# A change to a kernel

A Trainium2 kernel in raw Bass. Each change is traced through the code before it is run; then its result is given, and at the end why.

## The inputs

From the reference program:

~~~python
D_MODEL = 1024
BATCH = 1
SEQ = 256
DEPTH = 2
N_MIXERS = 2
N_META = 16
N_HEADS = 16
QK_NOPE_DIM = 64
QK_ROPE_DIM = 32
QK_HEAD_DIM = QK_NOPE_DIM + QK_ROPE_DIM
V_HEAD_DIM = 64
Q_LORA_RANK = 384
KV_LORA_RANK = 256
ROPE_THETA = 10000.0
Q_BLOCK = 128
POOL_WINDOWS = (2, 4, 8, 16)
N_POOL_GROUPS = len(POOL_WINDOWS)
POOL_GROUP_DIM = D_MODEL // N_POOL_GROUPS
D_FF = 2816
CONV_WIDTH = 3
NORM_EPS = 1e-6
N_MLA_LAYERS = len(range(0, DEPTH, N_MIXERS))
N_POOL_LAYERS = DEPTH - N_MLA_LAYERS
DEPTH_2 = 1
GLA_HEADS = 4
GLA_DK = 64
GLA_DV = 128
GLA_QK_DIM = GLA_HEADS * GLA_DK
GLA_V_DIM = GLA_HEADS * GLA_DV
GATE_RANK = 16
GATE_NORMALIZER = 16.0
CHUNK = 64
CONV_DIM = 512
IN_SPLITS = (GLA_QK_DIM, GLA_QK_DIM, GLA_V_DIM, GLA_V_DIM, GATE_RANK, CONV_DIM, CONV_DIM, CONV_DIM)
IN_DIM = sum(IN_SPLITS)
MIX_DIM = GLA_V_DIM + CONV_DIM
FFN_HIDDEN = int(math.ceil(8 * D_MODEL / 3 / 256) * 256)
PLE_DIM = 256
_drawn_inputs = setup_inputs
def setup_inputs(seed=0):
    out = dict(first_inputs(seed))
    for name, value in second_inputs(seed + 1).items():
        if name != "x":
            out[name + "_2"] = value
    return out
def setup_inputs(seed=0):
    import zlib
    import numpy as np
    out = dict(_drawn_inputs(seed))
    spreads = {}
    factors = {'ffn_conv_b': 4.541, 'b_gate_2': 7.221, 'gn_g_2': 7.096, 'ln2_g_2': 3.187, 'ln3_g_2': 8.0}
    for name, (base, spread) in spreads.items():
        noise = np.random.default_rng([zlib.crc32(name.encode()), seed]).standard_normal(out[name].shape)
        drawn = base * np.exp(spread * noise) if base else spread * noise
        out[name] = __import__('jax').numpy.asarray(drawn.astype(out[name].dtype))
    for name, factor in factors.items():
        out[name] = (out[name] * factor).astype(out[name].dtype)
    return out
~~~

## The kernel

This version passes the check below. Parts that the changes do not touch are left out, as marked.

~~~python
from contextlib import ExitStack
import numpy as np
import concourse.bass as bass
from concourse import mybir
F32 = mybir.dt.float32
F32R = mybir.dt.float32r
BF16 = mybir.dt.bfloat16
I32 = mybir.dt.int32
ALU = mybir.AluOpType
ACT = mybir.ActivationFunctionType
AX = mybir.AxisListType.X
BY_SQRT = ("c", "post0", "fpost0", "post1", "fpost1", "out")
# ... lines 13 to 17 left out
T1 = META + SEQ
HISTORY = 2
FF = 2816
FC = FF // P
NH, NOPE, ROPE, VD = 16, 64, 32, 64
QR, KVR = 384, 256
# ... lines 24 to 29 stand in the diff
PTOFF = [0, T1, T1 + 176]
SCALE = float(NOPE + ROPE) ** -0.5
EPS = 1e-6
WINDOWS = (2, 4, 8, 16)
GH, GDK, GDV = 4, 64, 128
FAR, DIAGONAL = 7, 8
# ... lines 36 to 50 left out
    at = 0
# ... lines 52 to 61 left out
STREAM = [
    ("dq", 1, 24, 3, "v"), ("dkv", 1, 16, 2, "v"), ("dkr", 1, 16, 2, "v"),
    ("uqn", 1, 24, 8, "a"), ("uqr", 1, 24, 8, "v"), ("uk", 1, 16, 8, "a"), ("uv", 1, 16, 6, "v"),
    ("wo", 4, 16, 2, "a"),
# ... lines 66 to 75 left out
FIRST_UNIT, FIRST_BLOCK, UNITS, BLOCKS = {}, {}, [], []
for _name, _units, _tiles, _blocks, _eng in STREAM:
    FIRST_UNIT[_name], FIRST_BLOCK[_name] = len(UNITS), len(BLOCKS)
    for _u in range(_units):
        _n = len(UNITS)
        for _b in range(_blocks):
            _bank = UV_BANKS[_b] if _name == "uv" else WO_BANKS[_u][_b] if _name == "wo" else (3 * (_n % 2) + _b) % 6
            BLOCKS.append(dict(unit=_n, eng=_eng, bank=_bank,
                               freed=1 + sum(1 for x in BLOCKS if x["eng"] == _eng)))
# ... lines 85 to 103 left out
        self.engine, self.sem, self.marks = engine, sem, marks
# ... lines 105 to 112 left out
    def step(self, name=None):
        self.n += 1
        if name is not None:
            self.marks[name] = (self.engine, self.n, self.label if self.i is not None else None)
        return self.sem, 1
    def now(self):
        return self.sem, self.n if self.i is None else self.i * self.stride + self.n
def program(nc, dram, marks, final):
    ctx = ExitStack()
    with ctx:
        def sb(name, shape, dt=F32, stack=None):
            return (stack or ctx).enter_context(nc.sbuf_tensor(name, shape, dt))
# ... lines 125 to 127 left out
        def done(name, i=None):
            engine, n, loop = marks.get(name, ("scalar", 1, None))
            stride = marks.get(("stride", engine, loop), 1)
            if final and name not in marks:
                raise KeyError(name)
            if isinstance(i, tuple):
                i, n = i[0], n - i[1] * stride
            return step_sems[engine], n if i is None else i * stride + n
        products = sem("products")
        high_parts, low_parts_v, low_parts_g = sem("high_parts"), sem("low_parts_v"), sem("low_parts_g")
        freed = {"v": sem("freed_v"), "a": sem("freed_a")}
# ... lines 139 to 155 left out
        uh = sb("u_high", [P, DC, T1], F32R)
        ul = sb("u_low", [P, DC, T1], F32R)
# ... lines 158 to 172 left out
        Q = sb("q_heads", [96, NH, T1], stack=mla)
        K = sb("k_heads", [96, NH, T1], stack=mla)
        V = sb("v_tokens", [96, 3, D], stack=mla)
# ... lines 176 to 178 left out
        att = ExitStack()
        rope = sb("rope", [P, 2, T1], stack=att)
        ropeR = sb("rope_r", [P, 2, T1], stack=att)
        ra = sb("rope_a", [P, T1], stack=att)
        rb = sb("rope_b", [P, T1], stack=att)
        kr = sb("k_rope", [P, T1], stack=att)
# ... lines 185 to 193 stand in the diff
        att.close()
        pl = ExitStack()
        pz = sb("pool_z", [P, 3, D], stack=pl)
        wm = sb("window_means", [P, 4, WIN], stack=pl)
        pl.close()
        gq = sb("gla_q", [P, 512])
# ... lines 200 to 212 left out
        bank = [ctx.enter_context(nc.psum_tensor(f"bank{b}", [P, 512], F32)) for b in range(8)]
# ... lines 214 to 226 left out
        def _(sp):
            sp.dma_start(par[:, 0:DC], dram["par"][:, 0:DC]).then_inc(gains_in, 16)
            for p, cols in enumerate(first_pieces()):
# ... lines 230 to 241 left out
            for name, units, tiles, _, _ in STREAM:
                n0, cols, src = FIRST_UNIT[name], tiles * P, dram["w_" + name]
                if units < 8:
                    for u in range(units):
# ... lines 246 to 250 left out
                        sp.dma_start(raw[n % 2][:, 0:cols], src[u, :, :]).then_inc(loaded[n % 2], 16)
# ... lines 252 to 260 left out
                        if n == 1:
                            for dst, src_ in ((ident[:, :], dram["ident"]), (par[:, DC:NPAR], dram["par"][:, DC:NPAR]),
                                              (rope[:, :, :], dram["rope"]), (cmask[:, :], dram["cmask"])):
                                sp.dma_start(dst, src_).then_inc(tables_in, 16)
                else:
                    apart = 4 if not pool_share(n0 + 2) else 2 if not pool_share(n0 - 1) else 0
                    for u in range(apart):
                        slot_free(n0 + u, pool_share(n0 + u - 2))
                        sp.dma_start(raw[(n0 + u) % 2][:, 0:cols], src[u, :, :]).then_inc(loaded[(n0 + u) % 2], 16)
# ... lines 270 to 275 left out
                if name == "down0":
                    sp.wait_ge(*done("att out 7 low"))
# ... lines 278 to 304 left out
        def _(pe):
# ... lines 306 to 312 left out
            def bank_free(b, i=None, stride=0):
                before = BLOCKS[b]["before"]
                if before is not None:
                    x = BLOCKS[before]
                    pe.wait_ge(freed[x["eng"]], x["freed"] if i is None else i * stride + x["freed"])
# ... lines 318 to 323 left out
            def unit(n, T, xs, chunk_ready=None, middle=None, i=None, order=None, first_low=None, between={}):
                U = UNITS[n]
                nb, kc = U["blocks"], U["tiles"] // U["blocks"]
                if first_low is not None:
                    pe.wait_ge(*done(first_low))
                elif n > 0:
                    parts_ready(n, i)
                for b in range(nb):
                    bank_free(U["first"] + b, i, 2 * nb)
                for at, k in enumerate(order or range(kc)):
                    high_ready, low_ready = chunk_ready if isinstance(chunk_ready, tuple) else (chunk_ready, None)
                    if high_ready is not None:
                        high_ready(k)
                    if middle is not None and at == kc // 2:
                        middle()
                    if first_low is not None and k * nb * P == first_half(n):
                        parts_ready(n)
                    if at in between:
                        between[at]()
                    out = [bank[BLOCKS[U["first"] + b]["bank"]][:, 0:T] for b in range(nb)]
                    if low_ready is not None:
                        for b in range(nb):
                            hi, lo = weights(n, k * nb + b)
                            nc.tensor.matmul(out[b], hi, xs[0][:, k, 0:T], start=at == 0, stop=False)
                            nc.tensor.matmul(out[b], lo, xs[0][:, k, 0:T], start=False, stop=False)
                        low_ready(k)
                    for b in range(nb):
                        hi, lo = weights(n, k * nb + b)
                        if low_ready is not None:
                            last = nc.tensor.matmul(out[b], hi, xs[1][:, k, 0:T], start=False, stop=at == kc - 1)
                        else:
                            last = three(out[b], hi, lo, xs[0][:, k, 0:T], xs[1][:, k, 0:T], at == 0, at == kc - 1)
                        if at == kc - 1:
                            last.then_inc(products, 1)
            def blocks_in_turn(n, T, operands, kc, first_low=None, first=0, middle=None):
                U = UNITS[n]
# ... lines 360 to 401 left out
            def norm_rows(name, outs, first=0, signal=None):
                pe.wait_ge(*done(f"{name} inverse"))
# ... lines 404 to 413 left out
                    nc.tensor.matmul(bank[BLOCKS[b]["bank"]][:, 0:T1], wh[n % 2][:, 0:P], wh[n % 2][:, 0:T1],
                                     start=True, stop=True)
# ... lines 416 to 422 left out
                    nc.tensor.matmul(bank[BLOCKS[b]["bank"]][:, 0:P], ones[:, :], ones[:, :], start=True, stop=True)
# ... lines 424 to 446 left out
            def ffn_down(l, T):
# ... lines 448 to 458 left out
                if l < 2:
                    name, n = f"fpost{l}", -(-T // P)
                    unit(n0 + DC - 2, T, (xh, xl))
                    unit(n0 + DC - 1, T, (xh, xl), None,
# ... lines 463 to 476 left out
            unit(n, T1, (uh, ul), piece_ready)
            norm_sums("a0", f"a0 acc {DC - 2}", squares(0, T1), True)
            unit(n + 1, T1, (uh, ul), None, lambda: norm_rows("a0", token_rows(R_BANK, T1)))
            def latent_sums():
                sums = bank[NORM_BANK]
                nc.tensor.matmul(sums[:, 0:6], eps_w[:, :], ones[:, 0:6], start=True, stop=False, skip_group_check=True)
                for j, what, at in ((0, OVER_Q, 0), (QC, OVER_KV, 3)):
                    pe.wait_ge(*done(f"latent squares {j}"))
                    for i, (t0, nt_) in enumerate(TT):
# ... lines 486 to 489 left out
            unit(n + 2, T1, (uh, ul),
                 between={3: latent_sums, 4: lambda: norm_rows("c", token_rows(R_BANK, T1)),
                          6: lambda: norm_rows("c", token_rows(NORM_BANK, T1, P), 3, "c rows of kv")})
            for k in range(QC):
                u_ready("c")(k)
            blocks_in_turn(FIRST_UNIT["uqn"], T1, lambda b, k: (uh[:, k, :], ul[:, k, :]), QC, "uqn first low", 4)
            blocks_in_turn(FIRST_UNIT["uqr"], T1, lambda b, k: (uh[:, k, :], ul[:, k, :]), QC)
            for k in range(QC, QC + KC):
                u_ready("c")(k)
            blocks_in_turn(FIRST_UNIT["uk"], T1, lambda b, k: (uh[:, QC + k, :], ul[:, QC + k, :]), KC)
            def token_values(i):
                n = FIRST_UNIT["uv"]
# ... lines 502 to 507 stand in the diff
                    toks = slice(q0, q0 + nq)
                    nc.tensor.matmul(out, uh[:, QC + k, toks], wh[n % 2][:, at], start=k == 0, stop=False)
                    nc.tensor.matmul(out, uh[:, QC + k, toks], wl[n % 2][:, at], start=False, stop=False)
                    last = nc.tensor.matmul(out, ul[:, QC + k, toks], wh[n % 2][:, at],
                                            start=False, stop=k == KC - 1)
# ... lines 513 to 525 stand in the diff
                                            skip_group_check=True)
                last.then_inc(*S.step(f"scores {g}"))
# ... lines 528 to 533 stand in the diff
                    for half in range(2):
                        g = 2 * pair + half
                        last = nc.tensor.matmul(bank[6 + pair % 2][64 * half:64 * half + 64, k0:T1],
                                                V[0:nk, c, g * VD:(g + 1) * VD],
                                                PT[0:nk, half, PTOFF[c]:PTOFF[c] + T1 - k0],
                                                start=c == 0, stop=c == 2)
                        if c == 2:
# ... lines 541 to 546 stand in the diff
                at = (0, 96, 288)
                for out, t, c in ((bank[4][0:96, 0:96], 0, 0), (bank[4][0:96, 96:192], 1, 0),
# ... lines 549 to 555 stand in the diff
            pe.wait_ge(tables_in, 64)
            pe.wait_ge(*done("bf16 mask"))
            parts_ready(FIRST_UNIT["uv"])
            token_values(0)
            head_scores(0)
            token_values(1)
            head_scores(1)
            token_values(2)
# ... lines 564 to 577 stand in the diff
                        last = three(bank[BLOCKS[UNITS[n]["first"] + b]["bank"]][:, 0:T1], hi, lo,
                                     uh[:, k, 0:T1], ul[:, k, 0:T1], k == 0, k == DC - 1)
                        if k == DC - 1:
                            last.then_inc(products, 1)
# ... lines 582 to 600 stand in the diff
            last_sums("post0", len(TT))
            keep_busy(FIRST_UNIT["up0"], 4)
            norm_rows("post0", token_rows(R_BANK, T1))
            keep_busy(FIRST_UNIT["up0"], 11)
            ffn_up(0, T1, "f0")
            ffn_down(0, T1)
# ... lines 607 to 611 left out
            for half in range(2):
                for t, (t0, nt_) in enumerate(TT):
                    b = first + half * len(TT) + t
                    bank_free(b)
                    for g in range(2 * half, 2 * half + 2):
                        out = bank[BLOCKS[b]["bank"]][0:nt_, (g % 2) * 256:(g % 2) * 256 + 256]
                        high_ready, low_ready = high_then_low("a1")
                        for k in range(2):
# ... lines 620 to 622 left out
                            nc.tensor.matmul(out, uh[:, 2 * g + k, toks], wh[n % 2][:, at], start=k == 0, stop=False)
                            nc.tensor.matmul(out, uh[:, 2 * g + k, toks], wl[n % 2][:, at], start=False, stop=False)
                            if t == 0:
                                low_ready(2 * g + k)
                            last = nc.tensor.matmul(out, ul[:, 2 * g + k, toks], wh[n % 2][:, at],
# ... lines 628 to 632 left out
            for c in range(DC):
                half, g = c // 4, c // 2
                pe.wait_ge(freed["a"], BLOCKS[first + half * len(TT) + len(TT) - 1]["freed"])
                b = first + 2 * len(TT) + c
                bank_free(b)
                for t, (t0, nt_) in enumerate(TT):
                    last = nc.tensor.matmul(bank[BLOCKS[b]["bank"]][:, t0:T1], pz[0:nt_, t, c * P:(c + 1) * P],
                                            wm[0:nt_, g, WIN_AT[t]:WIN_AT[t] + T1 - t0],
                                            start=t == 0, stop=t == len(TT) - 1)
# ... lines 642 to 650 left out
            def level(l):
                if l == DIAGONAL:
                    pe.wait_ge(freed["v"], BLOCKS[FIRST_BLOCK["gin_k"] + 1]["freed"])
# ... lines 654 to 678 left out
            pe.wait_ge(freed["v"], BLOCKS[FIRST_BLOCK["gin_a"]]["freed"])
# ... lines 680 to 697 left out
            def gla_out():
                pe.wait_ge(*done(f"level {LEVEL_ORDER[8]} kept 1"))
                pe.wait_ge(freed["a"], BLOCKS[FIRST_BLOCK["gin_v"] + 3]["freed"])
# ... lines 701 to 757 left out
        def _(act):
            S = Steps("scalar", step_sems["scalar"], marks)
            def high(n, i=None, first=None, middle=None):
# ... lines 761 to 767 left out
                if first:
                    nc.scalar.activation(wh[n % 2][:, 0:split], raw[n % 2][:, 0:split], ACT.Copy).then_inc(*S.step(first))
                if middle:
                    middle()
                nc.scalar.activation(wh[n % 2][:, split:cols], raw[n % 2][:, split:cols], ACT.Copy).then_inc(high_parts, 1)
            def block_done(b, i=None, stride=0):
                act.wait_ge(products, b + 1 if i is None else i * stride + (b + 1))
            def square(name, c, src, T, sem_and_1, k=None, i=None):
                if name in SQUARES_IN_M:
                    nc.scalar.activation(m[:, c, 0:T], src, ACT.Square).then_inc(*sem_and_1)
# ... lines 778 to 786 left out
                nc.scalar.activation(sq[:, (c if k is None else k) % 2, 0:T], src, ACT.Square).then_inc(*sem_and_1)
# ... lines 788 to 790 left out
            def load_table(func):
                nc.scalar.activation(warm[:, :], ident[:, 0:1], func).then_inc(*S.step())
# ... lines 793 to 799 left out
            def post(name, c, n, b, gain, k=None, i=None, stride=0, scale=None):
                T = SEQ if name == "fpost1" else T1
                src = bank[BLOCKS[b]["bank"]][:, 0:T]
# ... lines 803 to 811 left out
                nc.scalar.activation(m[:, c, 0:T], src, ACT.Copy,
                                     scale=gain if scale is not None else pcol(gain, c)).then_inc(freed["a"], 1)
            def ffn_up(l, T, conv, skip=0):
                n0, b0 = FIRST_UNIT[f"up{l}"], FIRST_BLOCK[f"up{l}"]
                def x_high(turn_, j):
                    k, i = turn_
                    act.wait_ge(*done(f"x full {l} {k}", i))
                    nc.scalar.activation(xh[:, j, 0:T], xf[:, 0:T], ACT.Copy).then_inc(*S.step(f"x high {l} {k}"))
                def turn(j, place, before):
                    k, i = place
                    n = n0 + (j if i is None else 2 + int(k[1]))
                    U = UNITS[n]
                    def conv_parts():
                        if before is not None:
                            act.wait_ge(*done(f"x full {l} {k}", i))
                        for hf in range(2):
                            B = BLOCKS[U["first"] + hf]
                            act.wait_ge(freed["v"], B["freed"] if i is None else 4 * i + B["freed"])
                            nc.scalar.activation(cv[:, hf, 0:T], ur[:, hf, 2 + skip:2 + skip + T], ACT.Identity,
                                                 bias=pcol(f"cb{l}", hf * FC + j),
                                                 scale=pcol(f"cw{l}", (2 * 2 + hf) * FC + j))\
# ... lines 833 to 847 left out
                def silu(n, i, k):
                    B = BLOCKS[UNITS[n]["first"]]
                    act.wait_ge(freed["v"], B["freed"] if i is None else 4 * i + B["freed"])
# ... lines 851 to 868 left out
            nc.scalar.activation(warm[:, :], ones[:, 0:1], ACT.Copy).then_inc(*S.step())
            act.wait_ge(gains_in, 16)
            for p, cols in enumerate(first_pieces()):
# ... lines 872 to 877 left out
                nc.scalar.activation(wh[0][:, cols], raw[0][:, cols], ACT.Copy).then_inc(*signal)
# ... lines 879 to 885 left out
            load_table(ACT.Sqrt)
            for j in range(QC + KC):
                b = FIRST_BLOCK["dq"] + j
                act.wait_ge(freed["v"], BLOCKS[b]["freed"])
# ... lines 890 to 893 left out
            nc.scalar.activation(uqn_high[0], uqn_raw[0], ACT.Copy).then_inc(*S.step("uqn first high"))
            rms("c", 6)
            nc.scalar.activation(uqn_high[1], uqn_raw[1], ACT.Copy).then_inc(high_parts, 1)
            for j in range(QC + KC):
                act.wait_ge(*done(f"latent {j}"))
                g = pcol("q_norm", j) if j < QC else pcol("kv_norm", j - QC)
                nc.scalar.activation(uh[:, j, :], m[:, j, :], ACT.Copy, scale=g).then_inc(*S.step(f"c u high {j}"))
            high(n + 4)
            nc.scalar.activation(mask_b[:, :], cmask[:, :], ACT.Copy).then_inc(*S.step())
            nc.scalar.activation(ident_b[:, :], ident[0:96, 0:96], ACT.Copy).then_inc(*S.step("bf16 mask"))
            def heads_out(name, dst):
# ... lines 905 to 923 stand in the diff
                    nc.scalar.activation(PT[:, g % 2, 0:T1], bank[4][0:96, 0:T1], ACT.Copy)\
                        .then_inc(*S.step(f"transposed a {g}"))
                if s < NH:
                    act.wait_ge(*done(f"neg max {s}"))
# ... lines 928 to 941 stand in the diff
                for b in range(2):
                    post("post0", 2 * u + b, n, FIRST_BLOCK["wo"] + 2 * u + b, "mix_post0")
                if u == 3:
                    rms("post0", 3)
                high(n + 2)
            for c in range(DC):
# ... lines 948 to 955 left out
            for half in range(2):
                for t, (t0, nt_) in enumerate(TT):
                    b = FIRST_BLOCK["pool"] + half * len(TT) + t
                    block_done(b)
                    nc.scalar.activation(pz[0:nt_, t, half * 512:(half + 1) * 512], bank[BLOCKS[b]["bank"]][0:nt_, :],
                                         ACT.Copy, scale=nr[0:nt_, t:t + 1]).then_inc(freed["a"], 1)
            act.wait_ge(*done("pool gains"))
            n = FIRST_UNIT["pool"]
            for b in range(8):
                post("post1", b, n, FIRST_BLOCK["pool"] + 2 * len(TT) + b, psg[:, b:b + 1], scale=pcol("pool_scale", b))
# ... lines 966 to 980 left out
            nc.scalar.activation(ek[:, :], eq[:, :], ACT.Exp).then_inc(*S.step())
            act.wait_ge(*S.now())
            nc.scalar.activation(ek[:, :], ek[:, :], ACT.Ln, bias=1.0).then_inc(*S.step("gate log"))
            for v in range(2):
                for t in range(2):
# ... lines 986 to 988 left out
                    nc.scalar.activation(gv[:, t, v * 256:(v + 1) * 256], bank[BLOCKS[b]["bank"]][:, 0:256],
                                         ACT.Copy, scale=nr[:, t:t + 1]).then_inc(freed["a"], 1)
                high(n + 4 + v)
            def level_exps(l):
# ... lines 993 to 995 left out
                nc.scalar.activation(v(eq, 1), v(pre, 1), ACT.Exp).then_inc(*S.step(f"level {l} exp q"))
                nc.scalar.activation(v(ek, 0), v(suf, 0), ACT.Exp).then_inc(*S.step(f"level {l} exp k"))
# ... lines 998 to 1001 left out
            def conv_y_high(j):
                act.wait_ge(*done(f"conv y {j}"))
                nc.scalar.activation(xh[:, 4 + j, 0:T], xf[:, 0:T], ACT.Copy).then_inc(*S.step(f"conv y high {j}"))
# ... lines 1005 to 1020 left out
            act.wait_ge(freed["v"], BLOCKS[FIRST_BLOCK["gin_g"] + 3]["freed"])
            nc.scalar.activation(m[:, 0:4, 0:T], m[:, 0:4, 0:T], ACT.Silu).then_inc(*S.step("gla gate"))
            act.wait_ge(*done("gla out"))
            for pair in range(2):
                src = bank[6 + pair][:, :]
                nc.scalar.activation(m[:, 4 + 2 * pair:6 + 2 * pair, 0:T], src.rearrange("p (a t) -> p a t", a=2),
                                     ACT.Copy).then_inc(*S.step())
                step = S.step("gla out squares")
                nc.scalar.activation((eq, ek)[pair][:, :], src, ACT.Square).then_inc(*step)
# ... lines 1030 to 1035 left out
            for head in range(GH):
                act.wait_ge(*done(f"gla mix {head}"))
                nc.scalar.activation(xh[:, head, 0:T], m[:, 4 + head, 0:T], ACT.Copy)\
                    .then_inc(*S.step(f"gla mix high {head}"))
            for u in range(4):
                n = FIRST_UNIT["wout"] + u
                high(n + 2)
                for c in range(2 * u, 2 * u + 2):
                    act.wait_ge(freed["v"], BLOCKS[FIRST_BLOCK["wout"] + c]["freed"])
                    u_high("f2", c, T, META, "ln2")
                if u == 1:
                    act.wait_ge(p_in, 16)
                    for k in range(2):
                        nc.scalar.activation(xh[:, 8 + k, 0:T], cv[:, k, 0:T], ACT.Copy).then_inc(*S.step(f"p high {k}"))
            for b in range(8):
                block_done(FIRST_BLOCK["pproj"] + b)
                nc.scalar.activation(m[:, b, 0:T], bank[BLOCKS[FIRST_BLOCK["pproj"] + b]["bank"]][:, 0:T], ACT.Copy)\
                    .then_inc(freed["a"], 1)
# ... lines 1054 to 1056 left out
            with act.Fori(0, (DC - 2) // 2) as i:
                S.enter("down2", i)
                for k in range(2):
                    high(n0 + k + 2, i)
                    act.wait_ge(freed["v"], 2 * i + BLOCKS[b0 + k]["freed"])
                    u_high("e", 2 * i + k, T, META, "ln3", k, i)
                S.leave((DC - 2) // 2)
            for c in range(DC - 2, DC):
                high(n0 + c + 2)
                act.wait_ge(freed["v"], BLOCKS[b0 + c]["freed"])
                u_high("e", c, T, META, "ln3")
            for u in range(4):
# ... lines 1069 to 1071 left out
                def gate(b):
                    c = 2 * u + b
                    act.wait_ge(freed["v"], BLOCKS[FIRST_BLOCK["pgate"] + c]["freed"])
# ... lines 1075 to 1093 left out
        def _(dve):
# ... lines 1095 to 1108 left out
            def block_done(b, i=None, stride=0):
                dve.wait_ge(products, b + 1 if i is None else i * stride + (b + 1))
# ... lines 1111 to 1116 left out
            def norm(name, n):
                if name in BY_SQRT:
                    dve.wait_ge(*done(f"{name} rms"))
                    nc.vector.reciprocal(ny[:, 0:n], nt[:, 0:n]).then_inc(*S.step(f"{name} inverse"))
# ... lines 1121 to 1141 left out
                nc.vector.scalar_tensor_tensor(y, t, 5.0, y, ALU.add, ALU.mult).then_inc(*S.step(f"{name} inverse"))
# ... lines 1143 to 1153 left out
                nc.vector.tensor_tensor(out, bank[BLOCKS[b]["bank"]][:, 0:T], rows[:, 0:T], ALU.mult)\
                    .then_inc(*sem_and_1)
            def freed_wait(b, i=None):
                dve.wait_ge(freed["v"], BLOCKS[b]["freed"] if i is None else 4 * i + BLOCKS[b]["freed"])
            def add_post(name, nxt, gain, T, t0, unit):
# ... lines 1159 to 1163 left out
                def scale(c):
# ... lines 1165 to 1179 left out
                dve.wait_ge(high_parts, unit + 1)
# ... lines 1181 to 1183 left out
            def ffn_up(l, T, conv, name, skip=0):
# ... lines 1185 to 1188 left out
                def x_full(place, of):
                    k, i = place
                    dve.wait_ge(*done(f"silu {l} {of[0]}", of[1]))
# ... lines 1192 to 1248 left out
            nc.vector.memset(sm[:, :, :], 1.0).then_inc(*S.step())
# ... lines 1250 to 1284 left out
            for j in range(QC + KC + 1):
                if j == QC:
                    dve.wait_ge(*done("c rows of kv"))
# ... lines 1288 to 1290 left out
                if j >= 1:
# ... lines 1292 to 1294 left out
                    nc.vector.scalar_tensor_tensor(ul[:, c, :], m[:, c, :], g, uh[:, c, :].bitcast(F32),
# ... lines 1296 to 1299 left out
            b = FIRST_BLOCK["dkr"]
            dve.wait_ge(*S.now())
            for hf, dst in ((0, kr), (1, rb)):
                block_done(b + hf)
                nc.vector.tensor_tensor(dst[:, :], bank[BLOCKS[b + hf]["bank"]][:, 0:T1], ropeR[:, hf, :], ALU.mult)\
                    .then_inc(freed["v"], 1)
# ... lines 1306 to 1308 left out
            for q4 in range(4):
                if q4 == 1:
                    low(5)
                b = FIRST_BLOCK["uqr"] + 2 * q4
                for hf, dst in ((0, ra), (1, rb)):
                    block_done(b + hf)
                    if hf == 0:
                        dve.wait_ge(*S.now())
                    nc.vector.tensor_tensor(dst[:, :], bank[BLOCKS[b + hf]["bank"]][:, 0:T1], rope[:, hf, :], ALU.mult)\
                        .then_inc(freed["v"], 1)
# ... lines 1319 to 1324 stand in the diff
                block_done(b)
                nc.vector.tensor_copy(V[0:nq, t, half * 512:(half + 1) * 512], bank[BLOCKS[b]["bank"]][0:nq, :])\
                    .then_inc(freed["v"], 1)
            def att_low(pair):
# ... lines 1329 to 1335 stand in the diff
                    low(FIRST_UNIT["wo"] + 1)
                if s < NH:
                    X, Y, p = bank[s % 2], bank[2 + s % 2], s % 2
                    dve.wait_ge(*done(f"scores {s}"))
                    for t, src in enumerate((X[0:96, 0:96], X[0:96, 96:288], Y[0:80, 0:T1])):
                        nc.vector.reduce_max(mx[0:QT[t][1], p, t:t + 1], src, AX).then_inc(*S.step())
# ... lines 1342 to 1369 stand in the diff
            ffn_up(0, T1, True, "f0")
            ffn_down_lows(0)
            add_post("fpost0", "a1", "mix_pre1", T1, 0, FIRST_UNIT["down0"] + DC + 1)
            norm("a1", tiles_of(T1))
            add_post("post1", "f1", "ffn_pre1", SEQ + HISTORY, META - HISTORY, FIRST_UNIT["pool"] + 2)
            ffn_up(1, SEQ, True, "f1", HISTORY)
# ... lines 1376 to 1380 left out
            n, b = FIRST_UNIT["gin_a"], FIRST_BLOCK["gin_a"]
            scaled(glr[:, :], b, (freed["v"], 1), T)
            for pair in range(2):
                block_done(b + 1 + pair)
                nc.vector.scalar_tensor_tensor(gq[:, pair * T:(pair + 1) * T], bank[BLOCKS[b + 1 + pair]["bank"]][:, 0:T],
                                               float(GDK) ** -0.5, rows[:, 0:T], ALU.mult, ALU.mult)\
                    .then_inc(freed["v"], 1)
            low(n + 2)
            for pair in range(2):
                scaled(gk[:, pair * T:(pair + 1) * T], FIRST_BLOCK["gin_k"] + pair, (freed["v"], 1), T)
# ... lines 1391 to 1408 left out
            def level_operands(l):
# ... lines 1410 to 1413 left out
                dve.wait_ge(*done(f"level {l} exp q"))
                nc.vector.tensor_tensor(v(ql, 1), v(gq, 1), v(eq, 1), ALU.mult).then_inc(*S.step(f"level {l} q"))
                dve.wait_ge(*done(f"level {l} exp k"))
# ... lines 1417 to 1446 left out
            def conv_y(j):
# ... lines 1448 to 1452 left out
                freed_wait(FIRST_BLOCK["gin_c"] + 3 * j + 2)
# ... lines 1454 to 1476 left out
            for j in range(4):
# ... lines 1478 to 1491 left out
                if j == 3:
# ... lines 1493 to 1499 left out
                    for head in range(GH):
                        o = m[:, 4 + head, 0:T]
                        nc.vector.scalar_tensor_tensor(o, o, pcol("gn"), m[:, head, 0:T], ALU.mult, ALU.mult)\
                            .then_inc(*S.step(f"gla mix {head}"))
                    for head in range(GH):
                        dve.wait_ge(*done(f"gla mix high {head}"))
                        nc.vector.tensor_tensor(xl[:, head, 0:T], m[:, 4 + head, 0:T], xh[:, head, 0:T].bitcast(F32),
                                                ALU.subtract).then_inc(*S.step(f"gla mix low {head}"))
                    low(n + 8 + j)
            def add_block(c, b, i=None, stride=0):
                block_done(b, i, stride)
                nc.vector.tensor_tensor(h[:, c, META:T1], h[:, c, META:T1], bank[BLOCKS[b]["bank"]][:, 0:T], ALU.add)\
                    .then_inc(freed["v"], 1)
# ... lines 1513 to 1563 left out
        def _(pool):
# ... lines 1565 to 1592 left out
            def down(l, T):
                n0, b0, name = FIRST_UNIT[f"down{l}"], FIRST_BLOCK[f"down{l}"], f"fpost{l}"
# ... lines 1595 to 1602 left out
            pool.wait_ge(*done("constants"))
            for c in range(DC - 1):
                add_square("a0", c, T1, done(f"a0 sq {c}"))
            low(0)
            low(1)
            clear("a0")
# ... lines 1609 to 1615 stand in the diff
                    step = S.step(f"probs {g}")
                    nc.gpsimd.tensor_scalar(Pp[0:nq, p, at:at + w], Pp[0:nq, p, at:at + w], rc[0:nq, p, t:t + 1],
                                            None, ALU.mult).then_inc(*step)
            low(8)
            for u in range(4):
                for c in range(2 * u, min(2 * u + 2, DC - 2)):
                    add_square("post0", c, T1, done(f"post0 sq {c}"))
                low(FIRST_UNIT["wo"] + u + 2)
# ... lines 1624 to 1672 left out
def _tiles(w, nb, order="kb"):
# ... lines 1674 to 1725 left out
    par.update(q_norm=f("mla_q_norm")[0], kv_norm=f("mla_kv_norm")[0], pool_scale=f("pool_scale")[0],
               ln1=f("ln1_g_2")[0], ln2=f("ln2_g_2")[0], ln3=f("ln3_g_2")[0], lnf=f("lnf_g_2"),
               b_gate=f("b_gate_2")[0], conv2=f("conv_w_2")[0], gn=f("gn_g_2")[0])
# ... lines 1729 to 1750 left out
def kernel(**inputs):
# ... lines 1752 to 1755 left out
    for final in (False, True):
        nc = bacc.Bacc("TRN2", target_bir_lowering=False, num_devices=1)
        dram = {name: nc.dram_tensor(f"{name}_dram", a.shape, mybir.dt.from_np(a.dtype), kind="ExternalInput").ap()
                for name, a in arrays.items()}
        dram["out"] = nc.dram_tensor("out_dram", (P, DC, SEQ), F32, kind="ExternalOutput").ap()
# ... lines 1761 to 1764 left out
~~~

## The check

Each version is built for the chip and then run in the instruction-level simulator with its race detector on. The run must end, and the outputs must be finite and agree with the reference within bounds. A version can fail by a data race, a semaphore race, a deadlock, NaN or inf, wrong values, a read of memory that it has not written, or a refusal by the build. The simulator fills memory that was never written with NaN and refuses most reads of bytes that still belong to an earlier tile.

## Change 1, to the kernel above

~~~diff
--- before.py
+++ after.py
@@ -24,6 +24,7 @@
 QC, KC = QR // P, KVR // P
 TQ = 96
 QT = [(0, 96), (96, 96), (192, 80)]
+K_BY_VECTOR = (5, 6, 7)
 TT = [(0, P), (P, P), (2 * P, T1 - 2 * P)]
 WIN_AT = [0, T1, T1 + (T1 - P)]
 WIN = T1 + (T1 - P) + (T1 - 2 * P)
@@ -185,9 +186,9 @@
         cmask = sb("causal", [96, 96], stack=att)
         mx = sb("row_max", [96, 2, 3], stack=att)
         nb = sb("neg_max", [96, 2, 3], stack=att)
-        sm = sb("row_sum", [96, 3, 3], stack=att)
-        rc = sb("row_inv", [96, 3, 3], stack=att)
-        Pp = sb("probs", [96, 3, 560], stack=att)
+        sm = sb("row_sum", [96, 4, 3], stack=att)
+        rc = sb("row_inv", [96, 4, 3], stack=att)
+        Pp = sb("probs", [96, 4, 560], stack=att)
         mask_b = sb("causal_bf16", [96, 96], BF16, stack=att)
         ident_b = sb("ident_bf16", [96, 96], BF16, stack=att)
         PT = sb("probs_t", [96, 2, 528], stack=att)
@@ -502,6 +503,8 @@
                 half, (q0, nq) = i // 3, QT[i % 3]
                 b = UNITS[n]["first"] + i
                 bank_free(b)
+                if i == 2:
+                    pe.wait_ge(*done(f"k second head {K_BY_VECTOR[-1]}"))
                 out = bank[BLOCKS[b]["bank"]][0:nq, :]
                 for k in range(KC):
                     at = slice(k * D + half * 512, k * D + half * 512 + 512)
@@ -513,13 +516,14 @@
                 last.then_inc(products, 1)
             def head_scores(g):
                 X, Y = bank[g % 2], bank[2 + g % 2]
-                if g >= 2:
-                    pe.wait_ge(*done(f"exp {g - 2}"))
                 pe.wait_ge(freed["a"], BLOCKS[FIRST_BLOCK["uk"] + (5, 6, 7)[min(g, 2)]]["freed"])
+                pe.wait_ge(*done(f"k second head {(5, 6, 7)[min(g, 2)]}"))
                 pe.wait_ge(q_rope_in[g // 4], 64)
-                for out, last_keys, (q0, nq) in ((X[0:96, 0:96], X[0:96, 0:96], QT[0]),
-                                                 (X[0:96, 96:288], X[0:96, 192:288], QT[1]),
-                                                 (Y[0:80, 0:T1], Y[0:80, 192:T1], QT[2])):
+                for t, (out, last_keys, (q0, nq)) in enumerate(((X[0:96, 0:96], X[0:96, 0:96], QT[0]),
+                                                                (X[0:96, 96:288], X[0:96, 192:288], QT[1]),
+                                                                (Y[0:80, 0:T1], Y[0:80, 192:T1], QT[2]))):
+                    if g >= 2 and t != 1:
+                        pe.wait_ge(*done(f"exp {g - 2} of {max(t, 1)}"))
                     nc.tensor.matmul(out, Q[:, g, q0:q0 + nq], K[:, g, 0:q0 + nq], start=True, stop=False,
                                      skip_group_check=True)
                     last = nc.tensor.matmul(last_keys, ident_b[0:nq, 0:nq], mask_b[0:nq, 0:nq], start=False, stop=True,
@@ -528,6 +532,8 @@
             def pair_values(pair):
                 pe.wait_ge(*done(f"transposed a {2 * pair + 1}"))
                 pe.wait_ge(*done(f"transposed b {2 * pair + 1}"))
+                if pair == 0:
+                    pe.wait_ge(freed["v"], BLOCKS[FIRST_BLOCK["uv"] + 5]["freed"])
                 if pair >= 2:
                     pe.wait_ge(*done(f"att out {pair - 2} low"))
                 for c, (k0, nk) in enumerate(QT):
@@ -541,6 +547,8 @@
                             last.then_inc(*S.step(f"values {g}"))
             def head_transposes(g):
                 pe.wait_ge(*done(f"probs {g}"))
+                if g == 0:
+                    pe.wait_ge(freed["v"], BLOCKS[FIRST_BLOCK["uv"] + 3]["freed"])
                 if g >= 1:
                     pe.wait_ge(*done(f"transposed a {g - 1}"))
                     pe.wait_ge(*done(f"transposed b {g - 1}"))
@@ -549,7 +557,7 @@
                                   (bank[4][0:96, 192:272], 2, 0), (bank[5][0:96, 0:96], 1, 1),
                                   (bank[5][0:96, 96:176], 2, 1), (bank[5][0:80, 176:256], 2, 2)):
                     nq, nk = QT[t][1], QT[c][1]
-                    src = Pp[0:nq, g % 3, at[t] + 96 * c:at[t] + 96 * c + nk]
+                    src = Pp[0:nq, g % 4, at[t] + 96 * c:at[t] + 96 * c + nk]
                     last = nc.tensor.transpose(out, src, ident[0:nq, 0:nq])
                 last.then_inc(*S.step(f"transposes {g}"))
             pe.wait_ge(k_rope_in, 16)
@@ -564,14 +572,14 @@
             token_values(3)
             head_scores(2)
             token_values(4)
+            head_scores(3)
             token_values(5)
-            pe.wait_ge(freed["v"], BLOCKS[FIRST_BLOCK["uv"] + 5]["freed"])
-            def out_chunks(chunks):
-                n = FIRST_UNIT["wo"]
+            def out_chunks(u, chunks):
+                n = FIRST_UNIT["wo"] + u
                 for k in chunks:
                     if k == 0:
                         parts_ready(n)
-                        pe.wait_ge(*done(f"exp {NH - 2}"))
+                        pe.wait_ge(*done(f"exp {NH - 2 + u} of 2"))
                     att_ready(k)
                     for b in range(2):
                         hi, lo = weights(n, k * 2 + b)
@@ -582,19 +590,20 @@
             def att_ready(k):
                 pe.wait_ge(*done(f"att out {k} high"))
                 pe.wait_ge(*done(f"att out {k} low"))
-            for s in range(2, NH + 3):
-                if s + 1 < NH:
+            for s in range(2, NH + 4):
+                if 3 < s + 1 < NH:
                     head_scores(s + 1)
                 if s >= NH - 1:
-                    out_chunks(((0, 1), (2, 3), (4, 5), (6,))[s - NH + 1])
-                if s >= 4 and s % 2 == 0:
-                    pair_values((s - 4) // 2)
-                if s < NH + 2:
-                    head_transposes(s - 2)
-            out_chunks((7,))
+                    out_chunks(*((0, (0, 1)), (0, (2, 3)), (0, (4,)), (0, (5, 6)), (1, (0, 1)))[s - NH + 1])
+                if s >= 5 and s % 2 == 1:
+                    pair_values((s - 5) // 2)
+                if 3 <= s < NH + 3:
+                    head_transposes(s - 3)
+            out_chunks(1, range(2, 7))
+            out_chunks(0, (7,))
+            out_chunks(1, (7,))
             n = FIRST_UNIT["wo"]
-            for u in range(1, 3):
-                unit(n + u, T1, (uh, ul))
+            unit(n + 2, T1, (uh, ul))
             blocks_in_turn(n + 3, T1, lambda b, k: (uh[:, k, :], ul[:, k, :]), DC,
                            middle=lambda: norm_sums("post0", f"post0 acc {DC - 3}", squares(0, T1), True, late=(DC - 2,)))
             keep_busy_early(FIRST_UNIT["up0"])
@@ -905,19 +914,31 @@
                 for b in range(8):
                     block_done(FIRST_BLOCK[name] + b)
                     src = bank[BLOCKS[FIRST_BLOCK[name] + b]["bank"]]
-                    nc.scalar.activation(dst[0:64, 2 * b, :], src[0:64, 0:T1], ACT.Copy).then_inc(*S.step())
+                    nc.scalar.activation(dst[0:64, 2 * b, :], src[0:64, 0:T1], ACT.Copy)\
+                        .then_inc(*((freed["a"], 1) if name == "uk" and b in K_BY_VECTOR else S.step()))
+                    if name == "uk" and b in K_BY_VECTOR:
+                        continue
                     nc.scalar.activation(dst[0:64, 2 * b + 1, :], src[64:128, 0:T1], ACT.Copy)\
                         .then_inc(freed["a"], 1)
             heads_out("uqn", Q)
             high(FIRST_UNIT["uqn"] + 2)
             high(FIRST_UNIT["uqn"] + 3)
+            load_table(ACT.Exp)
             heads_out("uk", K)
             high(FIRST_UNIT["wo"])
-            for s in range(NH + 4):
+            def att_high(s):
+                if s >= 6 and s % 2 == 0:
+                    pair = (s - 6) // 2
+                    act.wait_ge(*done(f"values {2 * pair + 1}"))
+                    nc.scalar.activation(uh[:, pair, :], bank[6 + pair % 2][:, 0:T1], ACT.Copy)\
+                        .then_inc(*S.step(f"att out {pair} high"))
+            for s in range(NH + 5):
                 if s == NH:
                     high(FIRST_UNIT["wo"] + 1)
-                if 3 <= s <= NH + 2:
-                    g = s - 3
+                if s > NH:
+                    att_high(s)
+                if 4 <= s <= NH + 3:
+                    g = s - 4
                     act.wait_ge(*done(f"transposes {g}"))
                     if g >= 2:
                         act.wait_ge(*done(f"values {g - 2}"))
@@ -928,14 +949,11 @@
                     X, Y = bank[s % 2], bank[2 + s % 2]
                     for t, src in enumerate((X[0:96, 0:96], X[0:96, 96:288], Y[0:80, 0:T1])):
                         nq, at, w = QT[t][1], (0, 96, 288)[t], src.shape[1]
-                        step = S.step(f"exp {s}")
-                        nc.scalar.activation(Pp[0:nq, s % 3, at:at + w], src, ACT.Exp, bias=nb[0:nq, s % 2, t:t + 1],
-                                             scale=SCALE, accum_out=sm[0:nq, s % 3, t:t + 1]).then_inc(*step)
-                if s >= 5 and s % 2 == 1:
-                    pair = (s - 5) // 2
-                    act.wait_ge(*done(f"values {2 * pair + 1}"))
-                    nc.scalar.activation(uh[:, pair, :], bank[6 + pair % 2][:, 0:T1], ACT.Copy)\
-                        .then_inc(*S.step(f"att out {pair} high"))
+                        step = S.step(f"exp {s} of {t}")
+                        nc.scalar.activation(Pp[0:nq, s % 4, at:at + w], src, ACT.Exp, bias=nb[0:nq, s % 2, t:t + 1],
+                                             scale=SCALE, accum_out=sm[0:nq, s % 4, t:t + 1]).then_inc(*step)
+                if s <= NH:
+                    att_high(s)
             load_table(ACT.Sqrt)
             for u in range(4):
                 n = FIRST_UNIT["wo"] + u
@@ -1319,6 +1337,10 @@
                 freed_wait(b + 1)
                 nc.vector.tensor_tensor(m[:, q4, :], ra[:, :], rb[:, :], ALU.add).then_inc(*S.step(f"q rope {q4}"))
             low(6)
+            for b in K_BY_VECTOR:
+                block_done(FIRST_BLOCK["uk"] + b)
+                nc.vector.tensor_copy(K[0:64, 2 * b + 1, :], bank[BLOCKS[FIRST_BLOCK["uk"] + b]["bank"]][64:128, 0:T1])\
+                    .then_inc(*S.step(f"k second head {b}"))
             def keep_values(i):
                 half, t = i // 3, i % 3
                 b, nq = FIRST_BLOCK["uv"] + i, QT[t][1]
@@ -1329,7 +1351,13 @@
                 dve.wait_ge(*done(f"att out {pair} high"))
                 nc.vector.tensor_tensor(ul[:, pair, :], bank[6 + pair % 2][:, 0:T1], uh[:, pair, :].bitcast(F32),
                                         ALU.subtract).then_inc(*S.step(f"att out {pair} low"))
-            for s in range(NH + 4):
+            def row_inverse(g):
+                p = g % 4
+                dve.wait_ge(*done(f"exp {g} of 2"))
+                if g >= 4:
+                    dve.wait_ge(*done(f"probs {g - 4}"))
+                nc.vector.reciprocal(rc[:, p, :], sm[:, p, :]).then_inc(*S.step(f"row inverse {g}"))
+            for s in range(NH + 5):
                 for i in ((0,), (1,), (2, 3))[s] if s < 3 else ():
                     keep_values(i)
                 if s == NH + 1:
@@ -1342,28 +1370,26 @@
                     dve.wait_ge(*S.now())
                     nc.vector.tensor_scalar(nb[:, p, :], mx[:, p, :], -SCALE, None, ALU.mult)\
                         .then_inc(*S.step(f"neg max {s}"))
-                if s >= 6 and s % 2 == 0:
+                if s in (2, 3):
+                    keep_values(2 + s)
+                if s == NH:
+                    row_inverse(s - 1)
+                if s >= NH and s % 2 == 0:
                     att_low((s - 6) // 2)
-                if s == 2:
-                    keep_values(4)
-                    keep_values(5)
-                if 3 <= s <= NH + 2:
-                    g = s - 3
+                if 4 <= s <= NH + 3:
+                    g = s - 4
                     dve.wait_ge(*done(f"transposes {g}"))
                     if g >= 2:
                         dve.wait_ge(*done(f"values {g - 2}"))
                     nc.vector.tensor_copy(PT[0:96, g % 2, T1:T1 + 176], bank[5][0:96, 0:176]).then_inc(*S.step())
                     nc.vector.tensor_copy(PT[0:80, g % 2, 448:528], bank[5][0:80, 176:256])\
                         .then_inc(*S.step(f"transposed b {g}"))
-                if 1 <= s <= NH:
-                    g, p = s - 1, (s - 1) % 3
-                    dve.wait_ge(*done(f"exp {g}"))
-                    if g >= 3:
-                        dve.wait_ge(*done(f"probs {g - 3}"))
-                    nc.vector.reciprocal(rc[:, p, :], sm[:, p, :]).then_inc(*S.step(f"row inverse {g}"))
+                if 1 <= s < NH:
+                    row_inverse(s - 1)
+                if s >= 7 and s % 2 == 1 and s < NH:
+                    att_low((s - 7) // 2)
                 if s == 1:
                     low(FIRST_UNIT["wo"])
-            att_low(NH // 2 - 1)
             for u in range(3):
                 low(FIRST_UNIT["wo"] + u + 2)
             add_post("post0", "f0", "ffn_pre0", T1, 0, FIRST_UNIT["wo"] + 5)
@@ -1609,7 +1635,7 @@
             low(2)
             low(FIRST_UNIT["wo"])
             for g in range(NH):
-                p = g % 3
+                p = g % 4
                 pool.wait_ge(*done(f"row inverse {g}"))
                 for t, w in enumerate((96, 192, T1)):
                     nq, at = QT[t][1], (0, 96, 288)[t]
~~~

### Trace

1. Hunks in order.
 - `K_BY_VECTOR = (5, 6, 7)` is added.
 - `sm`, `rc` and `Pp` go from 3 to 4 slots, about 2264 B per partition more.
 - `token_values(2)` waits on `k second head 7`.
 - `head_scores` waits per tile, on `exp {g-2} of {max(t,1)}`, and on `k second head`.
 - `pair_values(0)` and `head_transposes(0)` gain waits on uv freed counts, replacing one wait on uv+5.
 - Transposes read `Pp` slot g%4 and run one trip later. `head_scores(3)` moves before `token_values(5)`.
 - `out_chunks` takes a unit, and wo unit 1 is interleaved.
 - On ScalarE, heads 11, 13 and 15 of K are dropped, the Exp table loads early, transposed copies lag by 4, and `att_high` moves.
 - VectorE gains three K copies, `row_inverse`, and new places for `keep_values` and `att_low`.
 - Pool uses p = g%4.

2. K copies. Unit uk is n=5, so its bank is (3+b)%6: b=5, 6, 7 lie in banks 2, 3, 4. ScalarE reads rows 0:64 and increments `freed["a"]` once; VectorE reads rows 64:128 and increments its step. `freed["a"]` therefore still rises once per block, 8 in all, as `BLOCKS` counts.
 Can a later writer of bank 2, 3 or 4 pass on `freed["a"]` alone? Bank 2 is next written by `head_scores(0)`, which waits `k second head 5`. Bank 3 goes to `head_scores(1)`, which waits 6. Bank 4 is used by the transposes or a uv block, and `token_values(2)` waits 7. For blocks 0 and 1, `UV_BANKS` is left out; banks 0 to 3 are taken by scores with no wait on `keep_values`, so uv must live in 4 to 7, and the wait at i == 2 fits bank 4 first used there.
 The two engines may read one bank together, but in different quadrants, which the Trainium skill's PSUM page says runs clean.

3. Do heads 11, 13 and 15 arrive before use? `head_scores(g)` with g≥2 waits `k second head 7`, last of three in-order VectorE steps. Rows 64:96 come from the rope DMA, disjoint from rows 0:64. The operands are legal: one fp32 PSUM source, an SBUF output. Closed.

4. Scores reuse. For g=2, t=0 waits `exp 0 of 1`, covering both reads of X (tiles 0 and 1, in order on ScalarE). t=1 lies in the same bank, covered by the same wait; t=2 waits `exp 0 of 2` for Y. VectorE's maxima on those banks precede `neg max 0`, which the exps follow. `nb` slot s%2 is rewritten after `scores s`, hence after `exp {s-2} of 2`. No gap there.

5. Four slots. `exp 4` writes `Pp` slot 0 and `sm` slot 0. ScalarE at s=4 first executes the branch `4 <= s <= NH + 3` and waits `transposes 0`; that follows `probs 0`, which follows `row inverse 0`, the last reader of the `sm` slot. `rc` slot 0 is rewritten by `row_inverse(4)` after `probs 0`. Pool and PE both index g%4. The memset of `sm[:, :, :]` covers the new slot, so rows 80:96 of column 2 are not NaN in the reciprocal. Each reader and writer agrees.

6. The removed uv+5 wait. `head_transposes(0)` writes banks 4 and 5 after uv+3; `pair_values(0)` writes bank 6 and reads the columns of heads 0 and 1 of `V` after uv+5. Does uv block 4 or 5 use bank 4 or 5? `UV_BANKS` is left out; blocks 2, 3 in 4, 5 and the rest in 6, 7 is what the waits imply. Printed lines show no conflict. `pair_values(1)` in bank 7 follows in PE order.

7. Start-up deadlock. PE: tv0, hs0, tv1, hs1, tv2, tv3, hs2, tv4, hs3, tv5. VectorE: keep 0, max 0; keep 1, max 1, inverse 0; keep 2, 3, max 2, keep 4, inverse 1; max 3, keep 5, inverse 2. Each keep or max follows an earlier PE item, and hs3 needs only `exp 1`, which needs `neg max 1`. Runs through.

8. Middle, s=7. PE: hs8 (exp 6), pair 1 (transposed 3), transposes 4. ScalarE s=7: transposes 3 (PE s=6), values 1 (PE s=5), exp 7. VectorE: max 7 (scores 7, PE s=6), transposed b 3, inverse 6, then `att_low(0)`, whose high half came at ScalarE s=6. Pair 2 at PE s=9 waits `att out 0 low`, from VectorE s=7. No cycle. `PT` slot g%2 is rewritten after values g-2.

9. The tail. `att_low` places: s=7, 9, 11, 13, 15 give pairs 0 to 4, and 16, 18, 20 give 5, 6, 7: all eight once. `att_high`: s=6, 8, ..., 20 give 0 to 7.
 PE s=15: chunks 0, 1; pair 5; transposes 12.
 VectorE s=16: inverse 15, `att_low(5)`, then transposed b 12. `att out 5 high` follows transposed a 12 and values 11, both behind PE s=15, so no cycle.
 PE s=17: chunk 4 (low at s=15), pair 6, transposes 14.
 PE s=18: chunks 5, 6 wait `att out 6`; ScalarE at 18 runs `att_high` first because s > NH, needing only values 13 from PE s=17; VectorE does `att_low(6)` before transposed b 14. Then transposes 15.
 PE s=19: tuple index 4, the last of five entries; unit 1 chunks 0, 1, then pair 7. `parts_ready(wo+1)` needs the high half (ScalarE s=16), VectorE's low (s=17) and Pool's `low(8)` after probs 15, whose inverse came at s=16. All are reached earlier.

10. Interleaved wo units. `products` must rise in block order: `out_chunks(0, (7,))` increments both blocks of unit 0 before `out_chunks(1, (7,))`. The matmuls complete in program order per the skill's TensorE page. Weights n=7 and 8 use slots 1 and 0 of `wh`. Is unit 1's bank free? `out_chunks` has no `bank_free`; it waits `exp 15 of 2`, right for banks 1 and 3. `WO_BANKS` is left out. If unit 1 sat in banks 4 or 5 this would race with transposed copies of head 15, but the per-head wait `NH - 2 + u` points at head 15's banks. This stays unproved rather than found.

11. `load_table(ACT.Exp)` writes `warm` from `ident`, as the earlier Sqrt load already did, and Copy is in every set by the skill's ScalarE page. Old `exp {g}` names vanish from all printed waits.

12. Nothing found fails. The riskiest new access is unit 1's early accumulation at s=19, closed by `done(f"exp {NH - 2 + u} of 2")` given head 15's banks; next is VectorE's K copy, closed by the `k second head` waits. A pass is forecast, with the left-out bank tables as the residual doubt.

Verdict before the run: it passes the check (chance of passing: 82 in 100).

### Result

The version passed the check. It also gave the right result on a Trainium2 chip.

## Why change 1 passed

A near version failed with a data race:

~~~text
PsumBankConflict: PSUM bank conflict (core 0): PE WRITE(bank4) and the earlier DVE READ(bank4) both use PSUM bank 4, partitions 64-95, and nothing orders them: the earlier instruction is DVE instruction #80 and engine PE is only synchronized with DVE instructions through #79.
Prior Instruction I-6878 : DVE TensorCopy wait:S[products]>=31 out=[dt.float32@k_heads_set+4080:[[4352, 64], [1, 272]]] in=[dt.float32@bank4_set+32768:[[512, 64], [1, 272]]]  update:S[vector_steps]++1
[cut]
~~~

From that version to this one:

~~~diff
--- before.py
+++ after.py
@@ -504,4 +504,6 @@
                 b = UNITS[n]["first"] + i
                 bank_free(b)
+                if i == 2:
+                    pe.wait_ge(*done(f"k second head {K_BY_VECTOR[-1]}"))
                 out = bank[BLOCKS[b]["bank"]][0:nq, :]
                 for k in range(KC):
@@ -521,6 +523,6 @@
                                                                 (X[0:96, 96:288], X[0:96, 192:288], QT[1]),
                                                                 (Y[0:80, 0:T1], Y[0:80, 192:T1], QT[2]))):
-                    if g >= 2:
-                        pe.wait_ge(*done(f"exp {g - 2} of {t}"))
+                    if g >= 2 and t != 1:
+                        pe.wait_ge(*done(f"exp {g - 2} of {max(t, 1)}"))
                     nc.tensor.matmul(out, Q[:, g, q0:q0 + nq], K[:, g, 0:q0 + nq], start=True, stop=False,
                                      skip_group_check=True)
~~~

The change could most easily have broken at bank 4. Block 7 of `uk` lies there by `(3 * (_n % 2) + _b) % 6` with unit 5 and b=7. Its upper rows are now read by VectorE's `tensor_copy` into `K[0:64, 2 * b + 1, :]`, while `freed["a"]` counts only ScalarE's copy of rows 0:64. A PE write gated by `freed["a"]` alone is therefore not ordered behind that read.

The passing version adds, at `if i == 2:`, `pe.wait_ge(*done(f"k second head {K_BY_VECTOR[-1]}"))`, before `token_values(2)` starts its matmuls.

The near version lacks it. Its message names a DVE TensorCopy with `products` >= 31, block 7 of `uk`, output offset 4080 = 15 × 272, so head 15, reading bank4. PE was synchronized only through DVE #79, where `k second head 6`, awaited by `head_scores(1)`, would leave it. The PE writer is not named; likely it is `token_values(2)`, next in PE order, whose 80 output rows reach partitions 64-95.

The deciding rule, from the PSUM skill page and the message, is that two engines touching one bank and 32-partition quadrant need an order. ScalarE's rows 0:64 and VectorE's rows 64:128 share no quadrant. The near version was not run on a chip.

The trace in hindsight. Step 2 decided it: it found that `freed["a"]` no longer covers VectorE's reads of banks 2, 3 and 4, and closed each with a `k second head` wait. The near version's message confirms that bank 4 was the place.



Steps 2 and 6 inferred the `UV_BANKS` layout from the waits, and step 10 left unit 1's banks open because `WO_BANKS` is left out. The passing check settles, for the simulator, that no conflict follows from either table; the chip run gave the right result. Step 12 ranked unit 1's early accumulation above the K copy, while the near failure lay at the K copy.

To carry over. When half of a PSUM block's evacuation moves to another engine while the freed count stays with the first, check that every next writer of that bank also waits on the second engine's last read.
